# A change to a kernel

A Trainium2 kernel in Tile for eight cores. Each change is traced through the code before it is run; then its result is given, and at the end why.

## The inputs

From the reference program:

~~~python
D_MODEL = 2048
BATCH = 1
SEQ = 256
DEPTH = 1
HEAD_DIM = 64
Q_CHUNK = 128
A_CONFIGS = ((128, 1), (512, 4), (2048, 16))
N_A_GROUPS = len(A_CONFIGS)
A_HEADS_PER_GROUP = 4
A_HEADS = N_A_GROUPS * A_HEADS_PER_GROUP
A_BLOCK = 128
B_HEADS = 8
MOBA_BLOCK = 256
MOBA_TOPK = 3
C_KV_HEADS = 3
C_GROUP = 4
C_HEADS = C_KV_HEADS * C_GROUP
CMP_STRIDE = 16
CMP_LEN = 2 * CMP_STRIDE
CMP_HIDDEN = 128
SLC_BLOCK = 64
SLC_TOPN = 16
WIN = 512
FORCE_SCORE = 1e9
N_HEADS = A_HEADS + B_HEADS + C_HEADS
MIX_WIDTH = N_HEADS * HEAD_DIM
A_WIDTH = 3 * A_HEADS * HEAD_DIM
B_WIDTH = 3 * B_HEADS * HEAD_DIM
C_Q_WIDTH = C_HEADS * HEAD_DIM
C_KV_WIDTH = 6 * C_KV_HEADS * HEAD_DIM
C_GATE_WIDTH = 3 * C_HEADS
IN_WIDTH = A_WIDTH + B_WIDTH + C_Q_WIDTH + C_KV_WIDTH + C_GATE_WIDTH
D_FF = 5632
CONV_WIDTH = 3
N_BUCKETS = 32
T5_MAX_DIST = 2048
EPS = 1e-6
NEG = -1e30
Q_SCALE = HEAD_DIM ** -0.5
kernel_name = "hybrid_dilated_moba_nsa_convffn"
_drawn_inputs = setup_float32
def setup_float32(seed: int = 0) -> dict:
    key = jax.random.key(0)
    ks = jax.random.split(key, 14)
    nrm = jax.random.normal
    f32 = jnp.float32
    return {
        "x": nrm(ks[0], (BATCH, SEQ, D_MODEL), f32),
        "rel_table": 0.5 * nrm(ks[1], (N_HEADS, N_BUCKETS), f32),
        "w_in": nrm(ks[2], (DEPTH, D_MODEL, IN_WIDTH), f32) * D_MODEL ** -0.5,
        "w_out": nrm(ks[3], (DEPTH, MIX_WIDTH, D_MODEL), f32) * MIX_WIDTH ** -0.5,
        "cmp_w1": nrm(ks[4], (DEPTH, 2, CMP_LEN * HEAD_DIM, CMP_HIDDEN), f32) * (CMP_LEN * HEAD_DIM) ** -0.5,
        "cmp_w2": nrm(ks[5], (DEPTH, 2, CMP_HIDDEN, HEAD_DIM), f32) * CMP_HIDDEN ** -0.5,
        "cmp_pe": 0.5 * nrm(ks[6], (DEPTH, 2, CMP_LEN, HEAD_DIM), f32),
        "norm_attn": 1.0 + 0.05 * nrm(ks[7], (DEPTH, D_MODEL), f32),
        "norm_mlp": 1.0 + 0.05 * nrm(ks[8], (DEPTH, D_MODEL), f32),
        "w_up": nrm(ks[9], (DEPTH, D_MODEL, 2 * D_FF), f32) * D_MODEL ** -0.5,
        "conv_w": nrm(ks[10], (DEPTH, CONV_WIDTH, 2 * D_FF), f32) * CONV_WIDTH ** -0.5,
        "conv_b": 0.02 * nrm(ks[11], (DEPTH, 2 * D_FF), f32),
        "w_down": nrm(ks[12], (DEPTH, D_FF, D_MODEL), f32) * D_FF ** -0.5,
        "norm_final": 1.0 + 0.05 * nrm(ks[13], (D_MODEL,), f32),
    }
def setup_float32(seed=0):
    import zlib
    import numpy as np
    out = dict(_drawn_inputs(seed))
    spreads = {}
    factors = {'norm_attn': 3.355, 'conv_b': 3.863, 'norm_mlp': 3.653}
    for name, (base, spread) in spreads.items():
        noise = np.random.default_rng([zlib.crc32(name.encode()), seed]).standard_normal(out[name].shape)
        drawn = base * np.exp(spread * noise) if base else spread * noise
        out[name] = __import__('jax').numpy.asarray(drawn.astype(out[name].dtype))
    for name, factor in factors.items():
        out[name] = (out[name] * factor).astype(out[name].dtype)
    return out
def setup_inputs():
    return {k: jnp.asarray(v).astype(jnp.bfloat16) for k, v in setup_float32(0).items()}
~~~

## The kernel

This version passes the check below.

~~~python
import contextlib
import math
import numpy as np
from concourse import bass, mybir
from concourse.expressions import smax
F32 = mybir.dt.float32
BF = mybir.dt.bfloat16
I32 = mybir.dt.int32
AF = mybir.ActivationFunctionType
ALU = mybir.AluOpType
AX = mybir.AxisListType
GROUP = [list(range(8))]
ALL8 = ("core_a", "core_b", "hbm")
EPS = 1e-6
NEG = -1e30
def input_shard_spec():
    return {
        "rel_table": (ALL8, None),
        "w_out": (None, None, ALL8),
        "w_down": (None, None, ALL8),
        "norm_final": (ALL8,),
        "norm_mlp": (None, ALL8),
    }
def _bucket(d):
    n = np.maximum(d, 0)
    nf = np.maximum(n, 1).astype(np.float32)
    large = 16 + (np.log(nf / np.float32(16)) / np.float32(math.log(128.0)) * 16).astype(np.int32)
    return np.where(n < 16, n, np.minimum(large, 31))
def _consts():
    d = np.arange(384) - 127
    onehot = np.zeros((8, 33, 384), np.float32)
    bk = _bucket(d)
    for p in range(8):
        onehot[p, bk, np.arange(384)] = 1.0
        ok = d >= 0
        if p == 0:
            ok = ok & (d <= 128)
        elif p == 1:
            ok = ok & (d % 4 == 0)
        elif p == 2:
            ok = ok & (d % 16 == 0)
        onehot[p, 32] = np.where(ok, 0.0, NEG)
        onehot[p, :32, ~ok] = 0.0
    eye = np.eye(128, dtype=np.float32)
    bf = np.concatenate([eye, eye[::-1]], 1)
    cm = np.full((128, 2, 4, 32), NEG, np.float32)
    cm[:, :, :, 15] = -1e29
    for t in range(256):
        for n in range(15):
            if 16 * n + 31 <= t:
                cm[t % 128, t // 128, :, n] = 0.0
    bf = np.concatenate([bf, cm.reshape(128, 256)], 1)
    flags = np.zeros((8, 128, 8), np.float32)
    offs = np.zeros((8, 16), np.int32)
    for p in range(8):
        c = 1.0 if p >= 5 else 0.0
        a = 1.0 if p < 3 else 0.0
        flags[p] = [c, 1 - c, 0.5 * c, 0.5 * c, 0.5 * c + 1 - c, 0.5 * c, a, 1 - a]
        offs[p, 14:16] = [c, 1 - c]
        if p < 5:
            q, k, v = (768 * p, 768 * p + 256, 768 * p + 512) if p < 3 else tuple(
                b + 256 * (p - 3) for b in (2304, 2816, 3328))
            offs[p, :3] = [q, k, v]
        else:
            g = p - 5
            kv = [4608 + 192 * i + 64 * g for i in range(6)]
            offs[p, 0] = 3840 + 256 * g
            offs[p, 3:10] = [kv[2], kv[4], kv[0], kv[1], kv[3], kv[5], 5708 + 12 * g]
    import ml_dtypes
    b16 = ml_dtypes.bfloat16
    return onehot.astype(b16), bf.astype(b16), flags, offs
def kernel(tc, ins, outs):
    nc = tc.nc
    onehot_np, bf_np, flags_np, offs_np = _consts()
    onehot_d = nc.inline_tensor(onehot_np, "c_onehot")
    bf_d = nc.inline_tensor(bf_np, "c_bf")
    flags_d = nc.inline_tensor(flags_np, "c_flags")
    offs_d = nc.inline_tensor(offs_np, "c_offs")
    out = outs[0]
    x = ins["x"]
    pid = nc.partition_id()
    sb = tc.sbuf_pool(name="sbuf", bufs=1)
    wk = tc.sbuf_pool(name="work", bufs=3)
    pp = tc.psum_pool(name="ps", bufs=6)
    po = tc.psum_pool(name="po", bufs=1)
    with sb as S, wk as W, pp as P, po as PO, tc.manual_schedule(), contextlib.ExitStack() as ag1:
        def bank():
            return P.tile([128, 512], F32, name="bank")
        def obank(i):
            return PO.tile([128, 512], F32, name="ob%d" % i)
        last = [None]
        def tc_last():
            return last[0]
        def mm(o_, l_, r_, st_, sp_=False):
            last[0] = nc.tensor.matmul(o_, lhsT=l_, rhs=r_, start=st_, stop=sp_, skip_group_check=True)
        def warm(n, t):
            pb = bank()
            for _ in range(n):
                i_ = nc.tensor.matmul(pb[:, 0:256], lhsT=t[:, 0:128], rhs=t[:, 0:256], start=True, stop=True, skip_group_check=True)
            return i_
        x_t = S.tile([128, 2, 2048], BF, name="x_t")
        cbf = S.tile([128, 512], BF, name="cbf")
        flg = S.tile([128, 8], F32, name="flg")
        oh = S.tile([33, 384], BF, name="oh")
        relT = S.tile([33, 4], BF, name="relT")
        rows1 = S.tile([128, 128], BF, name="rows1")
        rows2 = S.tile([46, 128], BF, name="rows2")
        rowsp = S.tile([128, 128], BF, name="rowsp")
        wq = S.tile([128, 16, 256], BF, name="wq")
        wkk = S.tile([128, 16, 256], BF, name="wkk")
        wv = S.tile([128, 16, 256], BF, name="wv")
        w1 = S.tile([128, 2, 16, 128], BF, name="w1")
        mhalf = S.tile([128, 2], F32, name="mhalf")
        dum = S.tile([128, 2], F32, name="dum")
        xv = x[0].rearrange("(q p) c -> p q c", p=128)
        nc.scalar.dma_start(out=rows1[0:16, :], in_=ins["norm_attn"][0, :].rearrange("(a b) -> a b", b=128))
        nc.scalar.dma_start(out=cbf[:], in_=bf_d[:, :])
        nc.vector.memset(relT[32:33, :], 1.0)
        nc.vector.memset(mhalf[:], -0.5)
        nc.scalar.activation(dum[:], mhalf[:], AF.Exp)
        nc.vector.memset(wv[:, :, 192:256], 0.0)
        for c4 in range(4):
            nc.sync.dma_start(out=x_t[:, :, 512 * c4:512 * c4 + 512], in_=xv[:, :, 512 * c4:512 * c4 + 512])
        with nc.allow_non_contiguous_dma(reason="tiny table"):
            nc.scalar.dma_start(out=relT[0:32, :], in_=ins["rel_table"][:, :].rearrange("h b -> b h"))
        nc.scalar.dma_start(out=oh[:], in_=onehot_d[bass.ds(pid, 1), :, :].rearrange("a p f -> (a p) f"))
        nc.scalar.dma_start(out=flg[:], in_=flags_d[bass.ds(pid, 1), :, :].rearrange("a p f -> (a p) f"))
        eye = cbf[:, 0:128]
        anti = cbf[:, 128:256]
        ev_s = S.tile([128, 8, 16], F32, name="ev_s")
        ev1 = [S.tile([128, 8, 256], BF, name="ev1_%d" % i) for i in range(2)]
        cc = ag1.enter_context(tc.collective(replica_groups=GROUP, shared_outs=[ev_s[:], ev1[0][:], ev1[1][:]], sems=3))
        sm = cc.sems
        w_in = ins["w_in"][0].rearrange("(k p) c -> p k c", p=128)
        def off(v, n):
            return nc.s_assert_within(v, 0, 5796 - n, skip_runtime_bounds_check_because="linear in the core index")
        p = nc.sync.partition_id()
        over = smax(p - 3, 0)
        notA, isC = (p + 5) // 8, (p + 3) // 8
        isAB = 1 - isC
        lin = p * 768 - over * 512
        o_q = off(lin + isC * 1024, 256)
        for kq in range(2):
            nc.sync.dma_start(out=wq[:, 8 * kq:8 * kq + 8, :], in_=w_in[:, 8 * kq:8 * kq + 8, bass.ds(o_q, 256)])
        o_k, o_v = off(lin + 256 + notA * 256, 256), off(lin + 512 + notA * 512, 256)
        kvg = smax(p - 5, 0)
        kv0 = kvg * 64 + 4608
        SYNC = mybir.DependencyInfo(mybir.DependencyClass.Sync, mybir.DependencyReason.DATA)
        chain = []
        def after(dma, ins_):
            if ins_ is not None:
                tc.add_manual_dep(dma.ins, ins_.ins.name, SYNC, reason="keep the DMA queues short for the exchanges")
        def chained(dma):
            if len(chain) >= 3:
                after(dma, chain[-3])
            chain.append(dma)
        def slot(dst, s, o):
            chained(nc.sync.dma_start(out=dst[:, :, 64 * s:64 * s + 64], in_=w_in[:, :, bass.ds(off(o, 64), 64)], cond=isC))
        ab_ = []
        for dst, o in ((wkk, o_k), (wv, o_v)):
            for kq in range(2):
                ab_.append(nc.sync.dma_start(out=dst[:, 8 * kq:8 * kq + 8, :], in_=w_in[:, 8 * kq:8 * kq + 8, bass.ds(o, 256)], cond=isAB))
                if dst is wv:
                    after(ab_[-1], ab_[-3])
        for s, i in enumerate((2, 4, 0, 1)):
            slot(wkk, s, kv0 + 192 * i)
        slot(wv, 2, kvg * 12 + 5708)
        def load_w1(i):
            for k in range(2):
                chained(nc.sync.dma_start(out=w1[:, i, 8 * k:8 * k + 8], in_=ins["cmp_w1"][0, i].rearrange("(i p) h -> p i h", p=128)[:, 8 * k:8 * k + 8, :]))
        load_w1(0)
        slot(wv, 0, kv0 + 192 * 3)
        slot(wv, 1, kv0 + 192 * 5)
        load_w1(1)
        w2 = S.tile([128, 3, 64], BF, name="w2")
        nc.gpsimd.dma_start(out=rowsp[0:32, :], in_=ins["cmp_pe"][0].rearrange("a (i l) e -> (a i) (l e)", l=2))
        for i, j in enumerate((0, 0, 1)):
            nc.gpsimd.dma_start(out=w2[:, i], in_=ins["cmp_w2"][0, j])
        wo = S.tile([128, 16, 256], BF, name="wo")
        xs = S.tile([128, 2, 256], BF, name="xs")
        nf = S.tile([128, 256], BF, name="nf")
        wu = S.tile([128, 16, 1280], BF, name="wu")
        wmix = S.tile([128, 16, 2, 64], BF, name="wmix")
        w_up = ins["w_up"][0].rearrange("(s m p) c -> p m s c", p=128, m=2)
        wuv = wu[:].rearrange("p (s m) c -> p m s c", m=2)
        wd = S.tile([128, 6, 8, 256], BF, name="wd")
        def load_wu(n, gate_=None):
            m, sg, j = n // 8, n % 8 // 2, n % 2
            ss = slice(2 * sg, 2 * sg + 2)
            d_ = nc.sync.dma_start(out=wuv[:, m, ss, 640 * j:640 * j + 640], in_=w_up[:, m, ss, bass.ds(pid * 704 + 5632 * j, 640)])
            after(d_, gate_)
            return d_
        def load_mix(j):
            nc.sync.dma_start(out=wmix[:, :, j, :], in_=ins["w_up"][0].rearrange("(k p) c -> p k c", p=128)[:, :, bass.ds(pid * 704 + 5632 * j + 640, 64)])
        wdr = ins["w_down"][0].rearrange("(c r) f -> r c f", c=8)
        def load_wd():
            for b in range(6):
                n = 128 if b < 5 else 64
                nc.sync.dma_start(out=wd[0:n, b], in_=wdr[128 * b:128 * b + n])
        qz = S.tile([128, 4, 256], BF, name="qz")
        K1 = S.tile([128, 2, 256], BF, name="K1")
        K2 = S.tile([128, 256], BF, name="K2")
        vz1 = [S.tile([128, 4, 128], BF, name="vz1%d" % st) for st in range(2)]
        vz2 = [S.tile([128, 2, 128], BF, name="vz2%d" % st) for st in range(2)]
        gv4 = S.tile([128, 4, 32], BF, name="gv4")
        gk = S.tile([128, 32], BF, name="gk")
        kc2 = S.tile([128, 2, 256], BF, name="kc2")
        vcb = S.tile([128, 2, 128], BF, name="vcb")
        act = S.tile([128, 6, 256], BF, name="act")
        ubs = [S.tile([128, 2, 258], BF, name="ub%d" % i) for i in range(3)]
        onesf = S.tile([128, 128], F32, name="onesf")
        onesb = S.tile([128, 8], BF, name="onesb")
        nc.vector.memset(onesf[:], 1.0)
        nc.vector.memset(qz[:], 0.0)
        nc.vector.memset(K2[64:128, :], 0.0)
        nc.vector.memset(K1[0:64, 0, :], 0.0)
        for t_ in (kc2, vcb, gv4, gk, vz1[0], vz1[1], vz2[0], vz2[1]):
            nc.vector.memset(t_[:], 0.0)
        nc.vector.memset(onesb[:], 1.0)
        for u in ubs:
            nc.vector.memset(u[:, :, 0:2], 0.0)
        def rows_T(rows, n, name, bk=None):
            v = (bk or obank(0))[:].bitcast(BF)[:, 0:128]
            nc.tensor.transpose(v[:, 0:n], rows[0:n, :], eye[0:n, 0:n])
            t = S.tile([128, n], F32, name=name)
            nc.vector.tensor_copy(t[:], v[:, 0:n])
            return t
        g1 = rows_T(rows1, 16, "g1")
        H = S.tile([128, 4, 256], BF, name="H")
        def hankel():
            pv = obank(1)
            nc.tensor.matmul(pv[0:4, 0:384], lhsT=relT[:], rhs=oh[:], start=True, stop=True)
            vec = S.tile([4, 384], BF, name="vec")
            nc.vector.tensor_copy(vec[:], pv[0:4, 0:384])
            vap = vec[:]
            for h in range(4):
                src = vec[h:h + 1, :]
                nc.gpsimd.dma_start(out=H[:, h, :], in_=bass.AP(src.tensor, src.offset, [list(src.ap[0]), [1, 128], [1, 256]]))
        xT = S.tile([128, 16, 256], BF, name="xT")
        ssp = S.tile([128, 2, 4], F32, name="ssp")
        jk = S.tile([128, 2, 512], BF, name="sqjunk")
        for kb in range(4):
            pt = [bank(), bank()]
            v = [t[:].bitcast(BF).rearrange("p (k t) -> p k t", k=4) for t in pt]
            for k in range(4):
                for q in range(2):
                    nc.tensor.transpose(v[k % 2][:, k // 2, 128 * q:128 * q + 128], x_t[:, q, 128 * (4 * kb + k):128 * (4 * kb + k) + 128], eye)
            if kb == 2:
                hankel()
            if kb == 3:
                r2a = rows_T(rowsp, 32, "r2a", obank(0))
            for k in (0, 1, 2, 3):
                kt = 4 * kb + k
                if k % 2:
                    nc.vector.tensor_scalar(xT[:, kt, :], v[k % 2][:, k // 2, :], g1[:, kt:kt + 1], None, op0=ALU.mult)
                else:
                    nc.scalar.activation(xT[:, kt, :], v[k % 2][:, k // 2, :], AF.Copy, scale=g1[:, kt:kt + 1])
            sl = slice(512 * kb, 512 * kb + 512)
            nc.scalar.activation(jk[:, 0], x_t[:, 0, sl], AF.Square, accum_out=ssp[:, 0, kb:kb + 1])
            nc.vector.tensor_tensor_reduce(jk[:, 1], x_t[:, 1, sl], x_t[:, 1, sl], 1.0, 0.0, ALU.mult, ALU.add, ssp[:, 1, kb:kb + 1])
        def rstd_of(ssq, name, n=2):
            t = S.tile([128, n], F32, name=name + "_m")
            nc.vector.tensor_scalar(t[:], ssq, 1.0 / 2048, EPS, op0=ALU.mult, op1=ALU.add)
            r = S.tile([128, n], F32, name=name)
            nc.gpsimd.tensor_tensor(r[:], t[:], mhalf[:, 0:n], op=ALU.pow)
            return r
        def bcast_rows(r, pb, name):
            for q in range(2):
                dg = W.tile([128, 128], F32, name="diagf")
                nc.vector.tensor_scalar(dg[:], eye, r[:, q:q + 1], None, op0=ALU.mult)
                mm(pb[:, 128 * q:128 * q + 128], onesf[:], dg[:], True, True)
            t = S.tile([128, 256], F32, name=name)
            nc.scalar.activation(t[:], pb[:, 0:256], AF.Copy)
            return t
        ssq1 = S.tile([128, 2], F32, name="ssq1")
        nc.vector.tensor_reduce(ssq1[:], ssp[:], op=ALU.add, axis=AX.X)
        rstd1 = rstd_of(ssq1[:], "rstd1")
        hr1 = S.tile([128, 2], F32, name="hr1")
        nc.gpsimd.tensor_scalar(hr1[:], rstd1[:], 0.5, None, op0=ALU.mult)
        pq = [bank(), bank()]
        def projQ(m, kq):
            for kt in range(8 * kq, 8 * kq + 8):
                mm(pq[m][:, 0:256], wq[:, kt, 128 * m:128 * m + 128], xT[:, kt, :], kt == 0, kt == 15)
        projQ(0, 0)
        projQ(1, 0)
        projQ(0, 1)
        projQ(1, 1)
        rbc1 = bcast_rows(rstd1, obank(0), "rbc1")
        for m in range(2):
            for hh in range(2):
                ps_ = slice(64 * hh, 64 * hh + 64)
                nc.vector.scalar_tensor_tensor(qz[ps_, 2 * m + hh, :], in0=pq[m][ps_, 0:256], scalar=0.125, in1=rbc1[ps_, :], op0=ALU.mult, op1=ALU.mult)
        def projT(m):
            pb = bank()
            for kt in range(16):
                mm(pb[:, 0:256], wkk[:, kt, 128 * m:128 * m + 128], xT[:, kt, :], kt == 0, kt == 15)
            return pb
        T0 = S.tile([128, 256], BF, name="T0")
        T1 = S.tile([128, 256], BF, name="T1")
        T0s = S.tile([128, 256], BF, name="T0s")
        sst = S.tile([128, 16], F32, name="sst")
        stats = sst[:].rearrange("p (s q h) -> p s q h", s=2, q=2)
        st2 = S.tile([128, 2, 2, 4], F32, name="st2")
        Pall = S.tile([128, 8, 384], BF, name="Pall")
        gate = S.tile([128, 2, 4, 3], F32, name="gate")
        gdb = [S.tile([128, 2, 4], F32, name="gdb%d" % i) for i in range(2)]
        def scores(br, h):
            kk = (T0[:] if h == 0 else K1[:, h // 2, :]) if br == 0 else (T0[:] if h % 2 else K2[:])
            sp = bank()
            mm(sp[:, 128:384], qz[:, h, 128:256], kk, True)
            mm(sp[:, 0:128], qz[:, h, 0:128], kk[:, 0:128], False)
            mm(sp[:, 0:128], H[:, h, 0:128], anti, False, True)
            mm(sp[:, 256:384], H[:, h, 0:128], anti, False)
            mm(sp[:, 128:256], H[:, h, 128:256], anti, False, True)
            return sp
        def softmax(br, h, sp):
            nm, dn = (stats[:, 0], stats[:, 1]) if br == 0 else (st2[:, 0], st2[:, 1])
            for q, sl in ((0, slice(0, 128)), (1, slice(128, 384))):
                nc.vector.reduce_max(nm[:, q, h:h + 1], sp[:, sl], axis=AX.X, negate=True)
            for q, sl in ((0, slice(0, 128)), (1, slice(128, 384))):
                nc.scalar.activation(Pall[:, 4 * br + h, sl], sp[:, sl], AF.Exp, bias=nm[:, q, h:h + 1], accum_out=dn[:, q, h:h + 1])
        pb = projT(0)
        nc.vector.tensor_tensor(T0[:], pb[:, 0:256], rbc1[:], op=ALU.mult)
        s00, s11, s13 = scores(0, 0), scores(1, 1), scores(1, 3)
        nc.scalar.activation(K2[0:64, :], T0[64:128, :], AF.Copy)
        nc.vector.tensor_scalar(T0s[64:128, :], T0[0:64, :], flg[0:64, 0:1], None, op0=ALU.mult)
        nc.vector.scalar_tensor_tensor(K1[64:128, 0, :], in0=T0[64:128, :], scalar=flg[64:128, 1:2], in1=T0s[64:128, :], op0=ALU.mult, op1=ALU.add)
        s01, s10 = scores(0, 1), scores(1, 0)
        softmax(0, 0, s00)
        nc.vector.tensor_scalar(T0s[0:64, :], T0[0:64, :], flg[0:64, 0:1], None, op0=ALU.mult)
        softmax(0, 1, s01)
        pb = projT(1)
        softmax(1, 1, s11)
        softmax(1, 3, s13)
        softmax(1, 0, s10)
        nc.vector.tensor_tensor(T1[:], pb[:, 0:256], rbc1[:], op=ALU.mult)
        nc.vector.scalar_tensor_tensor(K1[:, 1, :], in0=T1[:], scalar=flg[:, 1:2], in1=T0s[:], op0=ALU.mult, op1=ALU.add)
        for half, i in ((0, 0), (1, 0), (0, 1), (1, 1)):
            n = 256 - half
            nc.gpsimd.tensor_copy(kc2[64 * half:64 * half + 64, i, 0:n], T1[64 * i:64 * i + 64, half:256])
        kcp = S.tile([128, 2, 16, 16], BF, name="kcp")
        for i in range(2):
            base = kc2[:, i, :]
            src = bass.AP(base.tensor, base.offset, [list(base.ap[0]), [2, 16], [16, 15]])
            nc.gpsimd.tensor_tensor(kcp[:, i, :, 0:15], src, r2a[:, 16 * i:16 * i + 16].unsqueeze(2).broadcast_to([128, 16, 15]), op=ALU.add)
        pvb = [obank(0), obank(1)]
        def projG(st):
            for kt in range(16):
                mm(pvb[st][:, 128:256], xT[:, kt, 128 * st:128 * st + 128], wv[:, kt, 128:256], kt == 0, kt == 15)
        projG(0)
        s02, s03, s12 = scores(0, 2), scores(0, 3), scores(1, 2)
        softmax(0, 2, s02)
        softmax(0, 3, s03)
        cc.remote_dma_broadcast_einops(ev_s[:], sst[:], remote_sem=sm[0], repeat="R p f -> S p R f")
        softmax(1, 2, s12)
        projG(1)
        V4 = [S.tile([128, 256], BF, name="V4%d" % st) for st in range(2)]
        PTall = S.tile([128, 2, 2048], BF, name="x_t")[:].rearrange("p a b -> p (a b)")[:, 0:3072].rearrange("p (u c) -> p u c", u=8)
        def scale_d(br, h, e):
            D = W.tile([128, 2, 128], BF, name="D" if e is nc.vector else "Dp")
            for q in range(2):
                e.tensor_scalar(D[:, q], eye, gdb[br][:, q, h:h + 1], None, op0=ALU.mult)
            return D
        def turn(br, h, D):
            tp = bank()
            for b in range(3):
                mm(tp[:, 128 * b:128 * b + 128], Pall[:, 4 * br + h, 128 * b:128 * b + 128], D[:, min(b, 1)], b == 0, True)
            nc.scalar.activation(PTall[:, 4 * br + h], tp[:, 0:384], AF.Copy)
        def projV(st):
            for kt in range(16):
                mm(pvb[st][:, 0:128], xT[:, kt, 128 * st:128 * st + 128], wv[:, kt, 0:128], kt == 0, kt == 15)
            nc.scalar.activation(V4[st][:], pvb[st][:, 0:256], AF.Copy, scale=rstd1[:, st:st + 1])
            o2 = vz2[st][:, 0, :]
            nc.gpsimd.tensor_copy(bass.AP(o2.tensor, o2.offset, [list(o2.ap[0]), [192, 2], [1, 64]]),
                                  V4[st][:, 64:128].unsqueeze(1).broadcast_to([128, 2, 64]))
        def spread(st):
            v0 = W.tile([128, 64], BF, name="v0")
            nc.vector.tensor_scalar(v0[:], V4[st][:, 0:64], flg[:, 0:1], None, op0=ALU.mult)
            for par in range(2):
                o1 = vz1[st][:, par, 64 * par:64 * par + 64]
                nc.vector.scalar_tensor_tensor(bass.AP(o1.tensor, o1.offset, [list(o1.ap[0]), [256, 2], [1, 64]]),
                                               in0=V4[st][:].rearrange("p (a b e) -> p b a e", a=2, b=2)[:, par], scalar=flg[:, 1:2],
                                               in1=v0[:].unsqueeze(1).broadcast_to([128, 2, 64]), op0=ALU.mult, op1=ALU.add)
        hsq = S.tile([128, 2, 15], F32, name="hsq")
        hth = S.tile([128, 2, 15], F32, name="hth")
        def hidden(i):
            hp = bank()
            for j in range(16):
                mm(hp[:, 0:15], w1[:, i, j, :], kcp[:, i, j, 0:15], j == 0, j == 15)
            nc.scalar.activation(hsq[:, i], hp[:, 0:15], AF.Square)
            return hp[:, 0:15]
        def gelu1(i, hv):
            nc.vector.tensor_scalar(hsq[:, i], hsq[:, i], 0.044715, 1.0, op0=ALU.mult, op1=ALU.add)
        def gelu2(i, hv):
            nc.vector.tensor_tensor(hsq[:, i], hv, hsq[:, i], op=ALU.mult)
            nc.scalar.activation(hth[:, i], hsq[:, i], AF.Tanh, scale=0.7978845608028654)
        hk = hidden(0)
        th = [S.tile([128, 12], F32, name="th%d" % st) for st in range(2)]
        for st in range(2):
            nc.scalar.activation(th[st][:], pvb[st][:, 180:192], AF.Tanh, scale=hr1[:, st:st + 1])
        gelu1(0, hk)
        nc.vector.reciprocal(gdb[1][:], st2[:, 1])
        nc.vector.reciprocal(gdb[0][:], stats[:, 1])
        gelu2(0, hk)
        for st in range(2):
            nc.vector.scalar_tensor_tensor(
                gate[:, st], in0=th[st][:].rearrange("p (h b) -> p h b", h=4), scalar=flg[:, 2:3],
                in1=flg[:, 3:6].unsqueeze(1).broadcast_to([128, 4, 3]), op0=ALU.mult, op1=ALU.add)
        nc.vector.tensor_tensor(gdb[1][:], gdb[1][:], gate[:, :, :, 2], op=ALU.mult)
        nc.vector.tensor_tensor(gdb[0][:], gdb[0][:], gate[:, :, :, 1], op=ALU.mult)
        nc.vector.scalar_tensor_tensor(gk[:, 0:15], in0=hth[:, 0], scalar=1.0, in1=hk, op0=ALU.add, op1=ALU.mult)
        d13, d03 = scale_d(1, 3, nc.gpsimd), scale_d(0, 3, nc.gpsimd)
        d10 = scale_d(1, 0, nc.vector)
        projV(0)
        kp = bank()
        mm(kp[:, 0:32], w2[:, 0:2, :].rearrange("p a e -> p (a e)"), gk[:], True, True)
        sc = bank()
        mm(sc[:, 0:256], eye, cbf[:, 256:512], True)
        kc = S.tile([128, 32], BF, name="kc")
        nc.vector.tensor_scalar(kc[:], kp[:, 0:32], 0.5, None, op0=ALU.mult)
        turn(1, 0, d10)
        d11 = scale_d(1, 1, nc.vector)
        for q in range(2):
            for h in range(4):
                o_ = 128 * q + 32 * h
                mm(sc[:, o_:o_ + 32], qz[:, h, 128 * q:128 * q + 128], kc[:], False, True)
        projV(1)
        turn(1, 1, d11)
        scv = sc[:, 0:256].rearrange("p (g n) -> p g n", n=32)
        mc = S.tile([128, 8], F32, name="mc")
        nc.vector.tensor_reduce(mc[:], scv, op=ALU.max, axis=AX.X)
        d12 = scale_d(1, 2, nc.vector)
        pc = S.tile([128, 8, 32], F32, name="pc")
        nc.vector.tensor_tensor(pc[:], scv, mc[:].unsqueeze(2).broadcast_to([128, 8, 32]), op=ALU.subtract)
        nc.scalar.activation(pc[:], pc[:], AF.Exp)
        d00 = scale_d(0, 0, nc.vector)
        turn(1, 2, d12)
        hw = hidden(1)
        turn(0, 0, d00)
        gelu1(1, hw)
        dc = S.tile([128, 8], F32, name="dc")
        nc.vector.tensor_reduce(dc[:], pc[:], op=ALU.add, axis=AX.X)
        gelu2(1, hw)
        d01 = scale_d(0, 1, nc.vector)
        nc.vector.reciprocal(dc[:], dc[:])
        nc.vector.scalar_tensor_tensor(gv4[:, :, 0:15], in0=hth[:, 1].unsqueeze(1).broadcast_to([128, 4, 15]), scalar=1.0,
                                       in1=hw.unsqueeze(1).broadcast_to([128, 4, 15]), op0=ALU.add, op1=ALU.mult)
        turn(0, 1, d01)
        mm(kp[:, 64:128], gv4[:].rearrange("p a e -> p (a e)"), w2[:, 2, :], True, True)
        turn(1, 3, d13)
        dcv = dc[:].rearrange("p (q h) -> p q h", q=2)
        nc.vector.tensor_tensor(dcv, dcv, gate[:, :, :, 0], op=ALU.mult)
        d02 = scale_d(0, 2, nc.vector)
        pcn = S.tile([128, 8, 32], BF, name="pcn")
        nc.vector.tensor_tensor(pcn[:], pc[:], dc[:].unsqueeze(2).broadcast_to([128, 8, 32]), op=ALU.mult)
        spread(0)
        cc.wait_inc(sm[0], 16, acquire=[ev_s[:]])
        nM = S.tile([128, 8], F32, name="nM")
        nc.vector.tensor_reduce(nM[:], ev_s[:, 0:3, 0:8].rearrange("p g n -> p n g"), op=ALU.min, axis=AX.X)
        for h in range(4):
            nc.scalar.activation(vcb[32 * h:32 * h + 32, h // 2, 64 * (h % 2):64 * (h % 2) + 64], kp[32 * h:32 * h + 32, 64:128], AF.Copy, scale=0.5)
        za = S.tile([128, 4, 8], F32, name="za")
        nc.vector.tensor_tensor(za[:, 3], sst[:, 0:8], nM[:], op=ALU.subtract)
        nc.vector.tensor_tensor(za[:, 0:3], ev_s[:, 0:3, 0:8], nM[:].unsqueeze(1).broadcast_to([128, 3, 8]), op=ALU.subtract)
        nc.vector.tensor_scalar(za[:, 3], za[:, 3], 0.0, None, op0=ALU.max)
        nc.scalar.activation(za[:], za[:], AF.Exp, scale=-1.0)
        turn(0, 2, d02)
        turn(0, 3, d03)
        spread(1)
        ct = bank()
        cv = ct[:].bitcast(BF)
        for q in range(2):
            nc.tensor.transpose(cv[:, 128 * q:128 * q + 128], pcn[:, 4 * q:4 * q + 4, :].rearrange("p h n -> p (h n)"), eye)
        nc.vector.tensor_tensor(za[:, 0:3], za[:, 0:3], ev_s[:, 0:3, 8:16], op=ALU.mult)
        nc.vector.tensor_tensor(za[:, 3], za[:, 3], sst[:, 8:16], op=ALU.mult)
        zs = S.tile([128, 8], F32, name="zs")
        nc.vector.tensor_reduce(zs[:], za[:, 0:3].rearrange("p g n -> p n g"), op=ALU.add, axis=AX.X)
        pcT = S.tile([128, 256], BF, name="pcT")
        nc.vector.tensor_copy(pcT[:], cv[:, 0:256])
        nc.vector.reciprocal(zs[:], zs[:])
        nc.vector.scalar_tensor_tensor(za[:, 3], in0=za[:, 3], scalar=flg[:, 6:7], in1=zs[:], op0=ALU.mult, op1=ALU.mult)
        alx = S.tile([128, 8, 64], BF, name="alx")
        nc.vector.tensor_scalar(alx[:], za[:, 3].unsqueeze(2).broadcast_to([128, 8, 64]), flg[:, 7:8], None, op0=ALU.add)
        ab = bank()
        alT = S.tile([128, 2, 256], F32, name="alT")
        def spread_alpha():
            for q in range(2):
                for pr in range(2):
                    mm(ab[:, 256 * pr + 128 * q:256 * pr + 128 * q + 128], alx[:, 4 * q + 2 * pr:4 * q + 2 * pr + 2, :].rearrange("p a e -> p (a e)"), eye, q == 0 and pr == 0, True)
            nc.scalar.activation(alT[:], ab[:].rearrange("p (a t) -> p a t", a=2), AF.Copy)
        for k in range(2):
            chained(nc.sync.dma_start(out=wo[:, 8 * k:8 * k + 8, :], in_=ins["w_out"][0].rearrange("(k p) c -> p k c", p=128)[:, 8 * k:8 * k + 8, :]))
        chained(nc.sync.dma_start(out=xs[:], in_=x[0, :, bass.ds(pid * 256, 256)].rearrange("(q p) c -> p q c", p=128)))
        for n in range(5):
            chained(load_wu(n))
        nc.sync.dma_start(out=rows2[0:2, :], in_=ins["norm_mlp"][0, :].rearrange("(a b) -> a b", b=128))
        cw, cb = ins["conv_w"], ins["conv_b"]
        for base, off_ in ((2, 0), (22, 5632)):
            for j in range(4):
                src = cw[0, j:j + 1] if j < 3 else cb[0:1]
                nc.sync.dma_start(out=rows2[base + 5 * j:base + 5 * j + 5, :],
                                    in_=src[:, bass.ds(pid * 704 + off_, 640)].rearrange("o (r c) -> (o r) c", c=128))
            half = 0 if off_ == 0 else 64
            nc.sync.dma_start(out=rows2[42:45, half:half + 64], in_=cw[0, :, bass.ds(pid * 704 + off_ + 640, 64)])
            nc.sync.dma_start(out=rows2[45:46, half:half + 64], in_=cb[0:1, bass.ds(pid * 704 + off_ + 640, 64)])
        nfs = ins["norm_final"][:]
        nc.sync.dma_start(out=nf[:], in_=bass.AP(nfs.tensor, nfs.offset, [[0, 128], [1, 256]]))
        pays = [S.tile([128, 256], BF, name="pay%d" % i) for i in range(2)]
        os_ = [bank(), bank()]
        for pr in range(2):
            o_ = os_[pr]
            n = 0
            for h in (2 * pr, 2 * pr + 1):
                for br in (1, 0):
                    u = 4 * br + h
                    vzz = [vz2[st][:, h % 2, :] if br else vz1[st][:, h, :] for st in range(2)]
                    mm(o_[:, 0:256], vzz[0], PTall[:, u, 0:256], n == 0)
                    mm(o_[:, 128:256], vzz[1], PTall[:, u, 256:384], False)
                    n += 1
            mm(o_[:, 0:256], vcb[:, pr, :], pcT[:], False, True)
            if pr == 0:
                spread_alpha()
            nc.vector.tensor_tensor(pays[pr][:], o_[:, 0:256], alT[:, pr, :], op=ALU.mult)
            cc.remote_dma_broadcast_einops(ev1[pr][:], pays[pr][:], remote_sem=sm[1 + pr], repeat="R p f -> S p R f")
        warm(2, pays[1])
        g_ = warm(6, pays[1])
        for n in range(5, 8):
            load_wu(n, g_)
        ob = [bank(), bank()]
        for m in range(2):
            for q in range(2):
                mm(ob[m][:, 128 * q:128 * q + 128], xs[:, q, 128 * m:128 * m + 128], eye, q == 0)
        r2T = rows_T(rows2, 46, "r2T", obank(1))
        for pr in range(2):
            cc.wait_inc(sm[1 + pr], 16, acquire=[ev1[pr][:]])
        ag1.close()
        late = contextlib.ExitStack()
        ev2 = [S.tile([128, 8, 256], BF, name="ev2_%d" % i) for i in range(2)]
        ev_q = S.tile([128, 8, 2], F32, name="ev_q")
        x2T = S.tile([128, 2, 256], BF, name="x2T")
        sq2 = S.tile([128, 2, 256], BF, name="sq2")
        x2r = S.tile([128, 2, 256], BF, name="x2r")
        pq2 = S.tile([128, 2], F32, name="pq2")
        p2s = [S.tile([128, 256], BF, name="p2_%d" % m) for m in range(2)]
        with tc.collective(replica_groups=GROUP, shared_outs=[ev_q[:], ev2[0][:], ev2[1][:]], sems=3) as cc:
            sm = cc.sems
            def evac(m):
                nc.vector.tensor_scalar(p2s[m][:], ob[m][:, 0:256], r2T[:, m:m + 1], None, op0=ALU.mult)
                cc.remote_dma_broadcast_einops(ev2[m][:], p2s[m][:], remote_sem=sm[m], repeat="R p f -> S p R f")
                nc.scalar.activation(sq2[:, m], ob[m][:, 0:256], AF.Square)
                nc.scalar.activation(x2T[:, m], ob[m][:, 0:256], AF.Copy)
            for pr in range(2):
                for m in range(2):
                    for s in range(8):
                        mm(ob[m][:, 0:256], wo[:, 2 * s + pr, 128 * m:128 * m + 128], ev1[pr][:, s, :], False, s == 7 and pr == 1)
                    if pr:
                        evac(m)
            sp2 = obank(0)
            for q in range(2):
                for m in range(2):
                    mm(sp2[:, 8 * q:8 * q + 8], sq2[:, m, 128 * q:128 * q + 128], onesb[:], m == 0, m == 1)
            nc.vector.tensor_copy(pq2[:], sp2[:, 0:16].rearrange("p (q o) -> p q o", q=2)[:, :, 0])
            cc.remote_dma_broadcast_einops(ev_q[:], pq2[:], remote_sem=sm[2], repeat="R p f -> S p R f")
            xb = obank(1)
            xbv = xb[:].bitcast(BF)[:, 0:512].rearrange("p (q f) -> p q f", q=2)
            for q in range(2):
                for m in range(2):
                    nc.tensor.transpose(xbv[:, q, 128 * m:128 * m + 128], x2T[:, m, 128 * q:128 * q + 128], eye)
            nc.scalar.activation(x2r[:], xbv, AF.Copy)
            warm(3, p2s[1])
            for i in range(2):
                cc.wait_inc(sm[i], 16, acquire=[ev2[i][:]])
            cc.wait_inc(sm[2], 16, acquire=[ev_q[:]])
        nc.scalar.activation(dum[:], mhalf[:], AF.Silu)
        eva = [S.tile([128, 16, 256], BF, name=n) for n in ("wq", "wkk", "wv")]
        ea = [eva[b // 2][:, 8 * (b % 2):8 * (b % 2) + 8, :] for b in range(6)]
        ea[5] = eva[2][0:64, 8:16, :]
        ev3 = [S.tile([128, 8, 256], BF, name="ev1_%d" % q) for q in range(2)]
        evr = [S.tile([128, 8, 1], F32, name="evr%d" % q) for q in range(2)]
        cc = late.enter_context(tc.collective(replica_groups=GROUP, shared_outs=ea + [t[:] for t in ev3 + evr], sems=7))
        sm = cc.sems
        cw_col = lambda kind, j, i: (2 + 5 * j + i) if kind == 0 else ((22 + 5 * j + i) if kind == 1 else 42 + j)
        def wu_l(kt, b, j):
            if b == 5:
                return wmix[:, kt, :, :].rearrange("p j c -> p (j c)")
            return wu[:, kt, 640 * j + 128 * b:640 * j + 128 * b + 128]
        rb2 = []
        def rstd2_bc():
            ssq2 = S.tile([128, 2], F32, name="ssq2")
            nc.vector.tensor_reduce(ssq2[:], ev_q[:].rearrange("p s q -> p q s"), op=ALU.add, axis=AX.X)
            rb2.append(rstd_of(ssq2[:], "rstd2"))
            rb2.append(bcast_rows(rb2[0], obank(0), "rbc2"))
        ub_ps = [bank() for _ in range(6)]
        for sg in range(4):
            for b in range(5):
                for j in range(2):
                    for s in (2 * sg, 2 * sg + 1):
                        mm(ub_ps[b][:, 256 * j:256 * j + 256], wu_l(2 * s, b, j), ev2[0][:, s, :], j == 0 and s == 0)
                if sg == 0 and b == 0:
                    for n in range(8, 16):
                        load_wu(n, tc_last() if n == 8 else None)
                    load_mix(0)
                    load_mix(1)
                    load_wd()
                if sg == 0 and b == 2:
                    rstd2_bc()
        state = {}
        def finish(b):
            us, accs, ms = state.pop(b)
            nj = len(accs)
            col = lambda j, t: r2T[:, cw_col(j if b < 5 else 2, t, b):cw_col(j if b < 5 else 2, t, b) + 1]
            for j in range(nj):
                if j == 0:
                    (nc.gpsimd if b < 4 else nc.vector).tensor_tensor(accs[j][:], ms[:], accs[j][:], op=ALU.add)
                else:
                    nc.vector.scalar_tensor_tensor(accs[j][:], in0=us[:, j, 1:257], scalar=col(j, 1), in1=accs[j][:], op0=ALU.mult, op1=ALU.add)
            for j in reversed(range(nj)):
                nc.vector.scalar_tensor_tensor(accs[j][:], in0=us[:, j, 0:256], scalar=col(j, 2), in1=accs[j][:], op0=ALU.mult, op1=ALU.add)
            sg = W.tile([128, 256], BF, name="sg")
            if b < 5:
                nc.scalar.activation(sg[:], accs[1][:], AF.Silu)
                nc.gpsimd.tensor_tensor(act[:, b, :], sg[:], accs[0][:], op=ALU.mult)
                cc.remote_dma_broadcast_einops(ea[b], act[:, b, :], remote_sem=sm[b // 3], repeat="R p f -> S p R f")
            else:
                nc.scalar.activation(sg[0:64, :], accs[0][64:128, :], AF.Silu)
                nc.vector.tensor_tensor(act[0:64, 5, :], sg[0:64, :], accs[0][0:64, :], op=ALU.mult)
                cc.remote_dma_broadcast_einops(ea[5], act[0:64, 5, :], remote_sem=sm[2], repeat="R p f -> S p R f")
        for b in range(6):
            nj = 2 if b < 5 else 1
            for j in range(nj):
                if b == 5:
                    for s in range(8):
                        mm(ub_ps[b][:, 0:256], wu_l(2 * s, b, 0), ev2[0][:, s, :], s == 0)
                for s in range(8):
                    mm(ub_ps[b][:, 256 * j:256 * j + 256], wu_l(2 * s + 1, b, j), ev2[1][:, s, :], False, s == 7)
            ub = ubs[b % 3]
            nc.vector.tensor_tensor(ub[:, 0:nj, 2:258], ub_ps[b][:].rearrange("p (j t) -> p j t", j=2)[:, 0:nj], rb2[1][:].unsqueeze(1).broadcast_to([128, nj, 256]), op=ALU.mult)
            accs = []
            for j in range(nj):
                a_ = W.tile([128, 256], BF, name="acc%d" % j)
                c = [r2T[:, i:i + 1] for i in (cw_col(j if b < 5 else 2, t, b) for t in range(4))]
                nc.scalar.activation(a_[:], ub[:, j, 2:258], AF.Identity, scale=c[0], bias=c[3])
                accs.append(a_)
                if j == 0:
                    ms = W.tile([128, 256], BF, name="ms")
                    nc.scalar.activation(ms[:], ub[:, 0, 1:257], AF.Copy, scale=c[1])
            state[b] = (ub, accs, ms)
            if b:
                finish(b - 1)
        finish(5)
        oap = out[0].rearrange("(q p) (c f) -> q p c f", q=2, c=8)
        ys = [bank(), bank()]
        def down(q, b):
            if b == 0:
                mm(ys[q][:, 0:256], eye, x2r[:, q, :], True)
            n = 128 if b < 5 else 64
            for s in range(8):
                mm(ys[q][:, 0:256], ea[b][:, s, 128 * q:128 * q + 128], wd[0:n, b, s, :], False, b == 5 and s == 7)
        ss3 = [S.tile([128, 1], F32, name="ss3_%d" % q) for q in range(2)]
        fin = [S.tile([128, 256], BF, name="fin%d" % q) for q in range(2)]
        def tail(q):
            jk3 = W.tile([128, 256], BF, name="sg")
            nc.scalar.activation(jk3[:], ys[q][:, 0:256], AF.Square, accum_out=ss3[q][:])
            cc.remote_dma_broadcast_einops(evr[q][:], ss3[q][:], remote_sem=sm[3 + q], repeat="R p f -> S p R f")
            nc.vector.tensor_tensor(fin[q][:], ys[q][:, 0:256], nf[:], op=ALU.mult)
            cc.remote_dma_broadcast_einops(ev3[q][:], fin[q][:], remote_sem=sm[5 + q], repeat="R p f -> S p R f")
        def store(q):
            cc.wait_inc(sm[3 + q], 16, acquire=[evr[q][:]])
            s3 = S.tile([128, 1], F32, name="s3_%d" % q)
            nc.vector.tensor_reduce(s3[:], evr[q][:].rearrange("p s o -> p (s o)"), op=ALU.add, axis=AX.X)
            r = rstd_of(s3[:], "rstd3_%d" % q, 1)
            cc.wait_inc(sm[5 + q], 16, acquire=[ev3[q][:]])
            o_ = S.tile([128, 8, 256], BF, name="ev2_%d" % q)
            for e, lo, hi in ((1, 6, 8), (0, 0, 3), (0, 3, 6)):
                if e:
                    nc.scalar.activation(o_[:, lo:hi, :], ev3[q][:, lo:hi, :], AF.Copy, scale=r[:, 0:1])
                else:
                    nc.vector.tensor_scalar(o_[:, lo:hi, :], ev3[q][:, lo:hi, :], r[:, 0:1], None, op0=ALU.mult)
            for lo, hi in ((0, 3), (3, 6), (6, 8)):
                nc.sync.dma_start(out=oap[q][:, lo:hi, :], in_=o_[:, lo:hi, :])
        cc.wait_inc(sm[0], 48, acquire=ea[0:3])
        for b in range(3):
            down(0, b)
        down(1, 0)
        down(1, 1)
        cc.wait_inc(sm[1], 32, acquire=ea[3:5])
        down(0, 3)
        down(0, 4)
        cc.wait_inc(sm[2], 16, acquire=[ea[5]])
        down(0, 5)
        tail(0)
        for b in range(2, 6):
            down(1, b)
        store(0)
        tail(1)
        store(1)
        late.close()
~~~

## The check

Each version is built for the chip and then run in the instruction-level simulator with its race detector on. The run must end, and the outputs must be finite and agree with the reference within bounds. A version can fail by a data race, a semaphore race, a deadlock, NaN or inf, wrong values, a read of memory that it has not written, or a refusal by the build. The simulator fills memory that was never written with NaN and refuses most reads of bytes that still belong to an earlier tile. Tile gives a tile its slot at its first write; tiles of one tag take their slots in the order in which the code first writes them, while other ready work may be reordered; a deadlock over slots is found when the kernel is built. The race detector takes semaphore waits and drains, with what follows from them, as order. Queue order serves between TensorE's matmuls and transposes, except in the row-tile case below; on another engine it does not order a compute instruction's write after an earlier compute instruction's read, whatever the distance. It also counts as data races, when nothing orders them, two engines on one PSUM bank and 32-partition quadrant, reads included; two matmuls from different row tiles of one tiling mode into one bank and quadrant; and two Pool instructions in which different Q7 cores both read or both write the same 16 partitions, the cores being counted from each operand's start partition. A wait on an engine's compute instruction covers its earlier compute instructions. Most reads of SBUF or PSUM bytes last written under another tensor's name are refused, padding included.

## Change 1, to the kernel above

~~~diff
--- before.py
+++ after.py
@@ -277,6 +277,17 @@
         rstd1 = rstd_of(ssq1[:], "rstd1")
         hr1 = S.tile([128, 2], F32, name="hr1")
         nc.gpsimd.tensor_scalar(hr1[:], rstd1[:], 0.5, None, op0=ALU.mult)
+        nc.gpsimd.dma_start(out=rows2[0:2, :], in_=ins["norm_mlp"][0, :].rearrange("(a b) -> a b", b=128))
+        pidg = nc.gpsimd.partition_id()
+        cw, cb = ins["conv_w"], ins["conv_b"]
+        for base, off_ in ((2, 0), (22, 5632)):
+            for j in range(4):
+                src = cw[0, j:j + 1] if j < 3 else cb[0:1]
+                nc.gpsimd.dma_start(out=rows2[base + 5 * j:base + 5 * j + 5, :],
+                                    in_=src[:, bass.ds(pidg * 704 + off_, 640)].rearrange("o (r c) -> (o r) c", c=128))
+            half = 0 if off_ == 0 else 64
+            nc.gpsimd.dma_start(out=rows2[42:45, half:half + 64], in_=cw[0, :, bass.ds(pidg * 704 + off_ + 640, 64)])
+            nc.gpsimd.dma_start(out=rows2[45:46, half:half + 64], in_=cb[0:1, bass.ds(pidg * 704 + off_ + 640, 64)])
         pq = [bank(), bank()]
         def projQ(m, kq):
             for kt in range(8 * kq, 8 * kq + 8):
@@ -434,75 +445,66 @@
         nc.vector.tensor_tensor(pc[:], scv, mc[:].unsqueeze(2).broadcast_to([128, 8, 32]), op=ALU.subtract)
         nc.scalar.activation(pc[:], pc[:], AF.Exp)
         d00 = scale_d(0, 0, nc.vector)
+        d02 = scale_d(0, 2, nc.gpsimd)
         turn(1, 2, d12)
         hw = hidden(1)
+        d01 = scale_d(0, 1, nc.vector)
         turn(0, 0, d00)
+        turn(0, 1, d01)
+        spread(0)
         gelu1(1, hw)
-        dc = S.tile([128, 8], F32, name="dc")
-        nc.vector.tensor_reduce(dc[:], pc[:], op=ALU.add, axis=AX.X)
-        gelu2(1, hw)
-        d01 = scale_d(0, 1, nc.vector)
-        nc.vector.reciprocal(dc[:], dc[:])
-        nc.vector.scalar_tensor_tensor(gv4[:, :, 0:15], in0=hth[:, 1].unsqueeze(1).broadcast_to([128, 4, 15]), scalar=1.0,
-                                       in1=hw.unsqueeze(1).broadcast_to([128, 4, 15]), op0=ALU.add, op1=ALU.mult)
-        turn(0, 1, d01)
-        mm(kp[:, 64:128], gv4[:].rearrange("p a e -> p (a e)"), w2[:, 2, :], True, True)
-        turn(1, 3, d13)
-        dcv = dc[:].rearrange("p (q h) -> p q h", q=2)
-        nc.vector.tensor_tensor(dcv, dcv, gate[:, :, :, 0], op=ALU.mult)
-        d02 = scale_d(0, 2, nc.vector)
-        pcn = S.tile([128, 8, 32], BF, name="pcn")
-        nc.vector.tensor_tensor(pcn[:], pc[:], dc[:].unsqueeze(2).broadcast_to([128, 8, 32]), op=ALU.mult)
-        spread(0)
         cc.wait_inc(sm[0], 16, acquire=[ev_s[:]])
         nM = S.tile([128, 8], F32, name="nM")
         nc.vector.tensor_reduce(nM[:], ev_s[:, 0:3, 0:8].rearrange("p g n -> p n g"), op=ALU.min, axis=AX.X)
-        for h in range(4):
-            nc.scalar.activation(vcb[32 * h:32 * h + 32, h // 2, 64 * (h % 2):64 * (h % 2) + 64], kp[32 * h:32 * h + 32, 64:128], AF.Copy, scale=0.5)
+        dc = S.tile([128, 8], F32, name="dc")
+        nc.vector.tensor_reduce(dc[:], pc[:], op=ALU.add, axis=AX.X)
         za = S.tile([128, 4, 8], F32, name="za")
         nc.vector.tensor_tensor(za[:, 3], sst[:, 0:8], nM[:], op=ALU.subtract)
         nc.vector.tensor_tensor(za[:, 0:3], ev_s[:, 0:3, 0:8], nM[:].unsqueeze(1).broadcast_to([128, 3, 8]), op=ALU.subtract)
         nc.vector.tensor_scalar(za[:, 3], za[:, 3], 0.0, None, op0=ALU.max)
+        gelu2(1, hw)
         nc.scalar.activation(za[:], za[:], AF.Exp, scale=-1.0)
+        nc.vector.reciprocal(dc[:], dc[:])
+        turn(1, 3, d13)
+        spread(1)
+        dcv = dc[:].rearrange("p (q h) -> p q h", q=2)
+        nc.vector.tensor_tensor(dcv, dcv, gate[:, :, :, 0], op=ALU.mult)
+        nc.vector.scalar_tensor_tensor(gv4[:, :, 0:15], in0=hth[:, 1].unsqueeze(1).broadcast_to([128, 4, 15]), scalar=1.0,
+                                       in1=hw.unsqueeze(1).broadcast_to([128, 4, 15]), op0=ALU.add, op1=ALU.mult)
+        nc.vector.tensor_tensor(za[:, 0:3], za[:, 0:3], ev_s[:, 0:3, 8:16], op=ALU.mult)
+        nc.vector.tensor_tensor(za[:, 3], za[:, 3], sst[:, 8:16], op=ALU.mult)
+        turn(0, 3, d03)
+        mm(kp[:, 64:128], gv4[:].rearrange("p a e -> p (a e)"), w2[:, 2, :], True, True)
         turn(0, 2, d02)
-        turn(0, 3, d03)
-        spread(1)
+        pcn = S.tile([128, 8, 32], BF, name="pcn")
+        nc.gpsimd.tensor_tensor(pcn[:], pc[:], dc[:].unsqueeze(2).broadcast_to([128, 8, 32]), op=ALU.mult)
+        for h in range(4):
+            nc.scalar.activation(vcb[32 * h:32 * h + 32, h // 2, 64 * (h % 2):64 * (h % 2) + 64], kp[32 * h:32 * h + 32, 64:128], AF.Copy, scale=0.5)
+        zs = S.tile([128, 8], F32, name="zs")
+        nc.vector.tensor_reduce(zs[:], za[:, 0:3].rearrange("p g n -> p n g"), op=ALU.add, axis=AX.X)
         ct = bank()
         cv = ct[:].bitcast(BF)
-        for q in range(2):
-            nc.tensor.transpose(cv[:, 128 * q:128 * q + 128], pcn[:, 4 * q:4 * q + 4, :].rearrange("p h n -> p (h n)"), eye)
-        nc.vector.tensor_tensor(za[:, 0:3], za[:, 0:3], ev_s[:, 0:3, 8:16], op=ALU.mult)
-        nc.vector.tensor_tensor(za[:, 3], za[:, 3], sst[:, 8:16], op=ALU.mult)
-        zs = S.tile([128, 8], F32, name="zs")
-        nc.vector.tensor_reduce(zs[:], za[:, 0:3].rearrange("p g n -> p n g"), op=ALU.add, axis=AX.X)
         pcT = S.tile([128, 256], BF, name="pcT")
-        nc.vector.tensor_copy(pcT[:], cv[:, 0:256])
         nc.vector.reciprocal(zs[:], zs[:])
         nc.vector.scalar_tensor_tensor(za[:, 3], in0=za[:, 3], scalar=flg[:, 6:7], in1=zs[:], op0=ALU.mult, op1=ALU.mult)
-        alx = S.tile([128, 8, 64], BF, name="alx")
-        nc.vector.tensor_scalar(alx[:], za[:, 3].unsqueeze(2).broadcast_to([128, 8, 64]), flg[:, 7:8], None, op0=ALU.add)
+        alx = S.tile([128, 8], BF, name="alx")
+        nc.vector.tensor_scalar(alx[:], za[:, 3], flg[:, 7:8], None, op0=ALU.add)
         ab = bank()
         alT = S.tile([128, 2, 256], F32, name="alT")
-        def spread_alpha():
+        def before_end():
             for q in range(2):
-                for pr in range(2):
-                    mm(ab[:, 256 * pr + 128 * q:256 * pr + 128 * q + 128], alx[:, 4 * q + 2 * pr:4 * q + 2 * pr + 2, :].rearrange("p a e -> p (a e)"), eye, q == 0 and pr == 0, True)
+                nc.tensor.transpose(cv[:, 128 * q:128 * q + 128], pcn[:, 4 * q:4 * q + 4, :].rearrange("p h n -> p (h n)"), eye)
+            nc.vector.tensor_copy(pcT[:], cv[:, 0:256])
+            for q in range(2):
+                for h in range(4):
+                    ps_ = slice(64 * (h % 2), 64 * (h % 2) + 64)
+                    mm(ab[ps_, 256 * (h // 2) + 128 * q:256 * (h // 2) + 128 * q + 128], alx[:, 4 * q + h:4 * q + h + 1].broadcast_to([128, 64]), eye, q == 0 and h < 2, True)
             nc.scalar.activation(alT[:], ab[:].rearrange("p (a t) -> p a t", a=2), AF.Copy)
         for k in range(2):
             chained(nc.sync.dma_start(out=wo[:, 8 * k:8 * k + 8, :], in_=ins["w_out"][0].rearrange("(k p) c -> p k c", p=128)[:, 8 * k:8 * k + 8, :]))
         chained(nc.sync.dma_start(out=xs[:], in_=x[0, :, bass.ds(pid * 256, 256)].rearrange("(q p) c -> p q c", p=128)))
         for n in range(5):
             chained(load_wu(n))
-        nc.sync.dma_start(out=rows2[0:2, :], in_=ins["norm_mlp"][0, :].rearrange("(a b) -> a b", b=128))
-        cw, cb = ins["conv_w"], ins["conv_b"]
-        for base, off_ in ((2, 0), (22, 5632)):
-            for j in range(4):
-                src = cw[0, j:j + 1] if j < 3 else cb[0:1]
-                nc.sync.dma_start(out=rows2[base + 5 * j:base + 5 * j + 5, :],
-                                    in_=src[:, bass.ds(pid * 704 + off_, 640)].rearrange("o (r c) -> (o r) c", c=128))
-            half = 0 if off_ == 0 else 64
-            nc.sync.dma_start(out=rows2[42:45, half:half + 64], in_=cw[0, :, bass.ds(pid * 704 + off_ + 640, 64)])
-            nc.sync.dma_start(out=rows2[45:46, half:half + 64], in_=cb[0:1, bass.ds(pid * 704 + off_ + 640, 64)])
         nfs = ins["norm_final"][:]
         nc.sync.dma_start(out=nf[:], in_=bass.AP(nfs.tensor, nfs.offset, [[0, 128], [1, 256]]))
         pays = [S.tile([128, 256], BF, name="pay%d" % i) for i in range(2)]
@@ -517,9 +519,9 @@
                     mm(o_[:, 0:256], vzz[0], PTall[:, u, 0:256], n == 0)
                     mm(o_[:, 128:256], vzz[1], PTall[:, u, 256:384], False)
                     n += 1
+            if pr == 0:
+                before_end()
             mm(o_[:, 0:256], vcb[:, pr, :], pcT[:], False, True)
-            if pr == 0:
-                spread_alpha()
             nc.vector.tensor_tensor(pays[pr][:], o_[:, 0:256], alT[:, pr, :], op=ALU.mult)
             cc.remote_dma_broadcast_einops(ev1[pr][:], pays[pr][:], remote_sem=sm[1 + pr], repeat="R p f -> S p R f")
         warm(2, pays[1])
~~~

### Trace

1. Hunks, in order.
- Hunk 1: thirteen small DMAs into `rows2` go to the gpsimd queue, indexed by a new `pidg = nc.gpsimd.partition_id()`.
- Hunk 2a: `d02` moves to gpsimd (tag `Dp`); `d01`, `turn(0, 0)`, `turn(0, 1)`, `spread(0)` move earlier; the `sm[0]` wait follows them.
- Hunk 2b: `dc`, `gelu2(1, hw)`, `gv4`, `kp[:, 64:128]`, `vcb`, `turn(1, 3)`, `turn(0, 3)`, `turn(0, 2)`, `spread(1)` are reordered; `pcn` is computed on gpsimd.
- Hunk 2c: `alx` shrinks from [128, 8, 64] to [128, 8]; `before_end` holds the `ct` transposes, the `pcT` copy, eight M=64 matmuls into `ab`, and the `alT` copy. The old sync `rows2` loads go.
- Hunk 3: `before_end()` runs before the `vcb` matmul of pr 0.

2. `rows2`: is every byte written before `rows_T(rows2, 46, ...)`? Rows 0:2 come from `norm_mlp`. Base 2 gives j=0..3 rows 2:7, 7:12, 12:17, 17:22; base 22 gives 22:27 up to 37:42. Rows 42:45 and 45:46 get columns 0:64 and 64:128 on the two trips. All 46 rows by 128 columns are covered, with no overlap between DMAs. DMA count: 1 + 2·(4+2) = 13, agreeing with the removed list. The largest column end is 7·704 + 5632 + 704 = 11264, exactly the width of `conv_w`. There is no cast or transpose, and the gpsimd queue may carry plain DMAs. The read is through the same tile, so Tile puts the wait. The register is made on the engine that issues, as the existing `nc.sync.partition_id()` does for sync. `cw`, `cb`, `src`, `base`, `half` have no later reader that is not preceded by its own assignment: `kcp` assigns `base` and `src` afresh.

3. Tag `Dp`, `bufs=3`: d13, d03, d02 are its only tiles, so each gets a slot without waiting. Tag `D`: d10, d11, d12 fill three slots; d00 needs d10's, last read by `turn(1, 0, d10)`, written earlier; d01 needs d11's, last read by `turn(1, 1, d11)`, also earlier. No `D` write waits for a later reader. `gdb[0]`, read by d02, was finished by the multiply with `gate` well before.

4. Could the six `bank` slots lock? First writes in the new order: hk, kp, sc, tp10, tp11, tp12, hw, tp00, tp01, tp13, tp03, tp02, os_[0], ct, ab, os_[1]. At hw the tiles with later readers are kp only: sc's last reader is the `pc` subtract, above; hk's is `gk`. At tp00, tp01 and tp13 kp and hw are held, two of six. hw ends with the `gv4` instruction before `turn(0, 3)`; kp ends with the four `vcb` activations before os_. At ct only os_[0] is held; at ab os_[0] and ct, ct's reader being already issued; at os_[1] none of the earlier ones has a reader still to come. The maximum is far below six, so no slot cycle.

5. Data order inside the moved block. `gelu2(1, hw)` needs `hsq[:, 1]` from `gelu1`, earlier. `gv4` reads `hth[:, 1]` after the Tanh issued by `gelu2`. `mm(kp[:, 64:128], ...)` follows `gv4`. `vcb` reads kp after that matmul. `pcn` reads `dc` after the reduce, reciprocal and gate multiply. `za[:]` is read by Exp with rows 0:3 and 3 both written. `zs` sums after the multiply with `ev_s[:, 0:3, 8:16]`. `spread(0)` and `spread(1)` read `V4` after `projV(0)` and `projV(1)`. Reads of `ev_s` all follow `cc.wait_inc(sm[0], 16, acquire=[ev_s[:]])`. The send of `sst` stays much earlier on every core, and nothing moved ahead of it depends on another core, so the wait gains no cycle.

6. A cycle through engine order? ACT has the Tanh, then Exp of `za`, then the copy of `turn(1, 3)`. Vector issues the hv·hsq multiply after the `za` max and before `gv4`. The Tanh depends on vector work above it, Exp on the max above it, and `gv4` on the Tanh. PE then waits for `gv4`. All edges point forward in code order.

7. Pool operands. `pcn`: `pc` and `dc` are fp32 in SBUF, output bf16 in SBUF, all on 128 partitions from partition 0; no PSUM. d02 reads `eye` and a [128, 1] scalar. The neighbours on Pool are d13, d03, the `vz2` copies, then d02 and `pcn`, all starting at partition 0 with 128 partitions. So core k touches its own 16 in each, and no two cores meet. The outputs are a fresh third `Dp` slot and the once-written `pcn`.

8. `ab` matmuls. `lhsT=alx[:, 4*q+h : ...].broadcast_to([128, 64])` is K=128, M=64, column step 0; `rhs=eye`, N=128; output partitions 0:64 or 64:128. The Trainium skill's tensor-engine page has the output's start partition set the column tile, at 0/32/64/96, so 64 is legal. K=128 spans all rows, so there is one row tile and the row-tile conflict does not apply. Value: out[m, t] = alx[t, 4q+h]. The old code put head 2pr + m//64 at partition m, columns 256·pr + 128q; the new one puts head h at 64·(h%2), columns 256·(h//2) + 128q. For h=3, q=1: partitions 64:128, columns 384:512, the same in both.

9. Do the flags survive the split? `start` is true for q=0, h=0 and h=1. By the Trainium skill's PSUM page a `first_mm` clears the whole 2 KiB bank over the quadrants written: h=0 clears quadrants 0-1, h=1 clears 2-3. Then (q0,h2) and (q0,h3) at columns 256:384, (q1,h0) and (q1,h1) at 128:256, (q1,h2) and (q1,h3) at 384:512 find clear bits and overwrite. Each column and half is written once, 8·64·128 = 128·512 elements, so the `alT` read has no unwritten part. That ACT read waits on the last matmul, which covers the earlier ones.

10. `before_end` in the middle of an open group: os_[0] has its `start` at n == 0, and the transposes clear only ct's bank while h=0/1 clear only ab's. os_[0] keeps its bits, so the later `vcb` matmul with `False` adds. `pcT` is copied before that matmul, and `alT` before the `pays` multiply. For pr 1 both are reused unchanged. The loop names q and h inside `before_end` are local, so the outer loop is undisturbed.

11. Weighing: no fault was met. `alx` shrinks by 1008 bytes a partition and no other tile grows. The riskiest new access is the M=64 broadcast-weight matmul into two halves of `ab`; `q == 0 and h < 2` closes it, giving one clear per half. A lesser remainder is the builder's handling of the zero-step stationary operand, on which the printed lines show no refusal. The forecast is that the version should pass.

Verdict before the run: it passes the check (chance of passing: 88 in 100).

### Result

The version passed the check.

## Why change 1 passed

A near version read memory that it had not written, or went out of bounds:

~~~text
concourse.bass_interp.WorkerFailure: Worker process crashed during simulation: 1 (exit code 1), 2 (exit code 1), 3 (exit code 1), 4 (exit code 1), 5 (exit code 1), 6 (exit code 1), 7 (exit code 1), 8 (exit code 1)
Worker 1 raised RuntimeError: Attempt to read data for psum tensor bank_752 (id: 40) accessed memory that's potentially conflicting with
- bank_727 (line 88, id: 37)
(The other workers' errors are in this exception's `raised`, and on stderr.)
~~~

From that version to this one:

~~~diff
--- before.py
+++ after.py
@@ -499,5 +499,5 @@
                 for h in range(4):
                     ps_ = slice(64 * (h % 2), 64 * (h % 2) + 64)
-                    mm(ab[ps_, 256 * (h // 2) + 128 * q:256 * (h // 2) + 128 * q + 128], alx[:, 4 * q + h:4 * q + h + 1].broadcast_to([128, 64]), eye, q == 0 and h == 0, True)
+                    mm(ab[ps_, 256 * (h // 2) + 128 * q:256 * (h // 2) + 128 * q + 128], alx[:, 4 * q + h:4 * q + h + 1].broadcast_to([128, 64]), eye, q == 0 and h < 2, True)
             nc.scalar.activation(alT[:], ab[:].rearrange("p (a t) -> p a t", a=2), AF.Copy)
         for k in range(2):
~~~

The riskiest place is the split of the alpha spread into M=64 matmuls. Before, each output covered partitions 0 to 127, so one `start` at `q == 0 and pr == 0` cleared all four quadrants of the `ab` bank. Now each `mm(ab[ps_, ...])` writes only partitions 0:64 or 64:128. The Trainium skill's PSUM page says a first matmul clears the written-bits of the whole 2 KiB bank, but only on the quadrants it writes. `q == 0 and h < 2` gives one clear to each half: h=0 takes quadrants 0 and 1, h=1 takes 2 and 3. The other six matmuls then find clear bits and overwrite.

The near version had `q == 0 and h == 0`. The written-bits of partitions 64:128 were never cleared, so the h=1 and h=3 outputs without `start` would accumulate, wherever those bits were still set, onto what the earlier tile in that slot had left. Its message fits: a read of `bank_752` met memory still belonging to `bank_727`. That `bank_752` is `ab` is likely; the differing `mm` line is the only change, so the fault is tied to it.

The other hazard, clearing the open `os_[0]` group, does not arise: `ct`, `ab` and `o_` are different banks.

On a chip. No chip run of this version is shown, and a pass in the simulator leaves that open.

The trace in hindsight. The forecast was right. Steps 8 and 9 decided it: the address mapping agrees with the old one, and h=0 and h=1 clear one half each. The count 8·64·128 = 65536 = 128·512 holds, as do the thirteen `rows2` DMAs, the column end 11264 and the 1008 bytes saved in `alx` (1024 less 16). In step 4 the live bank counts hold: one at `ct` besides itself, and nothing near six. Step 2's `pidg` rests on a builder behaviour not printed for gpsimd, and step 11 left the zero-step stationary operand open; the pass settles that the build and the simulator accept both. One detail of step 1 is false: `turn(0, 0, d00)` does not move earlier. It is an unchanged line of the diff, still between `hw = hidden(1)` and `gelu1(1, hw)`, while `d01`, `turn(0, 1, d01)` and `spread(0)` move up around it. Nothing later in the trace rests on that.

To carry over. When a matmul into a PSUM bank is split across partition halves, count the `start` flags per bank and quadrant: unless the region was memset to 0 first and no matmul there uses `start`, each half needs its quadrants cleared before any matmul there without `start`.
